# A change to a kernel

A Trainium2 kernel in raw Bass. Each change is traced through the code before it is run; then its result is given, and at the end why.

## The inputs

From the reference program:

~~~python
D_MODEL = 1024
BATCH = 1
SEQ = 512
DEPTH = 2
GRID_W = 64
CTX_LEN = 256
FOUR_GROUPS = 4
FOUR_GC = D_MODEL // 8
FOUR_WIDTH = FOUR_GROUPS * FOUR_GC
NA_HEADS = 8
NA_HEAD_DIM = D_MODEL // 16
NA_WIDTH = NA_HEADS * NA_HEAD_DIM
NA_WIN_ROWS = 8
NA_WIN_COLS = 16
POOL_SIZES = (2, 4, 8, 16)
POOL_GC = D_MODEL // len(POOL_SIZES)
MLP_HIDDEN = 4 * D_MODEL
N_MOD = 6
RMS_EPS = 1e-6
N_EVEN = (DEPTH + 1) // 2
N_ODD = DEPTH // 2
DEPTH_2 = 1
ATTN_HEAD_DIM = 64
ATTN_Q_HEADS = 16
ATTN_KV_HEADS = 2
ATTN_GROUP = ATTN_Q_HEADS // ATTN_KV_HEADS
ATTN_WIDTH = ATTN_Q_HEADS * ATTN_HEAD_DIM
ATTN_KV_WIDTH = ATTN_KV_HEADS * ATTN_HEAD_DIM
WINDOW = 128
ATTN_BLOCK = 128
HGRN_EXPAND = 128
HGRN_HEADS = D_MODEL // HGRN_EXPAND
HGRN_K = HGRN_EXPAND
HGRN_V = D_MODEL // HGRN_HEADS
HGRN_KEY_WIDTH = HGRN_HEADS * HGRN_K
HGRN_WIDTH = HGRN_HEADS * HGRN_V
CHUNK = 64
FFN_HIDDEN = -(-(8 * D_MODEL) // (3 * 256)) * 256
EPS = 1e-6
NEG_INF = -1e30
IN_WIDTH = sum(IN_SPLITS)
def setup_inputs(seed=0):
    out = dict(first_inputs(seed))
    for name, value in second_inputs(seed + 1).items():
        if name != "x":
            out[name + "_2"] = value
    return out
def setup_inputs(seed=0):
    import zlib
    import numpy as np
    out = dict(_drawn_inputs(seed))
    spreads = {}
    factors = {'norm1_g': 5.946,
     'q_norm_g': 8.0,
     'k_norm_g': 8.0,
     'rpb': 8.0,
     'norm_mix_g_2': 4.952,
     'b_in_2': 8.0,
     'attn_sinks_2': 58.927,
     'hgrn_lb_logits_2': 8.0,
     'hgrn_norm_g_2': 8.0,
     'norm_ffn_g_2': 3.247}
    for name, (base, spread) in spreads.items():
        noise = np.random.default_rng([zlib.crc32(name.encode()), seed]).standard_normal(out[name].shape)
        drawn = base * np.exp(spread * noise) if base else spread * noise
        out[name] = __import__('jax').numpy.asarray(drawn.astype(out[name].dtype))
    for name, factor in factors.items():
        out[name] = (out[name] * factor).astype(out[name].dtype)
    return out
~~~

## The kernel

This version passes the check below. Parts that the changes do not touch are left out, as marked.

~~~python
from contextlib import ExitStack
import numpy as np
import concourse.bass as bass
from concourse import mybir
F32 = mybir.dt.float32
F32R = mybir.dt.float32r
ALU = mybir.AluOpType
ACT = mybir.ActivationFunctionType
AX_X = mybir.AxisListType.X
P = 128
D = 1024
KC = D // P
S = 512
L = 256
BC = 256
# ... lines 16 to 18 left out
KB = 1024
NH, DH = 8, 64
ROWS, COLS, WIN = 8, 64, 32
QT, QC = 4, 16
W0 = [0, 8, 24, 32]
TOFF = [16, 8, 8, 0]
TMASK = [0, 1, 1, 2]
FG = 4
# ... lines 27 to 34 left out
NORM = {"x": 0, "ctx": 1, "mlp0": 2, "pool": 3, "mlp1": 4, "mix2": 5, "ffn": 6, "final": 7}
H_FROM = {"mlp0": FIRST["wout"], "pool": FIRST["mlp0"] + 28, "mix2": FIRST["mlp1"] + 28,
          "ffn": FIRST["wout2"], "final": FIRST["ffn"] + 30}
# ... lines 38 to 48 stand in the diff
HG_HEADS = 8
def build_program(nc, t):
    es = ExitStack()
    with es:
        def sem(name):
            return es.enter_context(nc.semaphore(name))
        base = 16512
        def at(name, shape, dt, offset):
            return nc.alloc_sbuf_tensor_at(name, shape, dt, offset=base + offset)
        o = 0
        h = at("h", [P, KC, S], F32, o); o += 16 * KB
# ... lines 60 to 67 stand in the diff
        A = o
        o += 92 * KB
        con = at("con", [P, C_END + 3], F32, o); o += 1568
        vec = at("vec", [P, V_END + 5], F32, o); o += 640
        bmod = at("bmod", [P, 96], F32, o); o += 384
# ... lines 73 to 79 left out
        rc = at("rc", [P, 2, 4], F32, o); o += 32
# ... lines 81 to 86 left out
        qT = at("qT", [P, 4, S], F32, A)
        kT = at("kT", [P, 4, S], F32, A + 8 * KB)
        kcT = at("kcT", [P, 4, L], F32, A + 16 * KB)
        vc = at("vc", [P, 2, S], F32, A + 20 * KB)
        fT = at("fT", [P, 4, S], F32, A + 24 * KB)
        vnat = at("vnat", [P, 4, S], F32, A + 24 * KB)
        vwin = at("vwin", [P, 2 * QT, S], F32, A + 32 * KB)
# ... lines 94 to 117 stand in the diff
        ml = at("ml", [P, KC, S], F32R, A + 48 * KB)
# ... lines 119 to 162 left out
        bank = [nc.alloc_psum_tensor(f"bank{i}", [P, S], F32) for i in range(8)]
        raw_full = [sem(f"raw_full{i}") for i in range(RAW)]
# ... lines 165 to 176 stand in the diff
        t_ready, uhi_ready, ulo_ready = sem("t_ready"), sem("uhi_ready"), sem("ulo_ready")
        gain_ready = sem("gain_ready")
        xhi_ready, xlo_ready, rsb_ready, first_done = sem("xhi_ready"), sem("xlo_ready"), sem("rsb_ready"), sem("first_done")
        ccol_full, ccol_ready = sem("ccol_full"), sem("ccol_ready")
        srow_full, srow_ready = sem("srow_full"), sem("srow_ready")
        ctx_full, ctx_free = sem("ctx_full"), sem("ctx_free")
        vwin_in, tab_in, dft_in, w4_in = (
            sem("vwin_in"), sem("tab_in"), sem("dft_in"), sem("w4_in"))
        hsq_ready, hsum_full, hroot_ready, hrstd_ready = (
            sem("hsq_ready"), sem("hsum_full"), sem("hroot_ready"), sem("hrstd_ready"))
        f_folded, cw_full, cw_ready, y_full, y_ready, four_full, four_hi, four_lo = (
            sem("f_folded"), sem("cw_full"), sem("cw_ready"), sem("y_full"), sem("y_ready"),
            sem("four_full"), sem("four_hi"), sem("four_lo"))
        tm_zero, tm_ready, s_full, smax, p_exp, p_recip, p_norm = (
            sem("tm_zero"), sem("tm_ready"), sem("s_full"), sem("smax"),
            sem("p_exp"), sem("p_recip"), sem("p_norm"))
        pt_full, pt_copied, o_full, o_hi, o_lo = sem("pt_full"), sem("pt_copied"), sem("o_full"), sem("o_hi"), sem("o_lo")
# ... lines 194 to 204 left out
        cum_ready, diff_ready, ex_done, qd_done, kd_done, qb_done, kr_done = (
            sem("cum_ready"), sem("diff_ready"), sem("ex_done"), sem("qd_done"), sem("kd_done"), sem("qb_done"), sem("kr_done"))
        krt_full, krt_copied, att_full, att_done, upd_full, st_done, oh_full = (
            sem("krt_full"), sem("krt_copied"), sem("att_full"), sem("att_done"), sem("upd_full"), sem("st_done"), sem("oh_full"))
        osq_ready, osum_full, oroot_ready, orstd_ready, on_ready, on_gated, yh_ready = (
            sem("osq_ready"), sem("osum_full"), sem("oroot_ready"), sem("orstd_ready"), sem("on_ready"), sem("on_gated"), sem("yh_ready"))
        y_hi, y_lo, m_hi, m_lo = sem("y_hi"), sem("y_lo"), sem("m_hi"), sem("m_lo")
# ... lines 212 to 218 stand in the diff
            return 2 * P if n else P
        ident = con[:, C_ID:C_ID + P]
        ones_h = con[:, C_ONH:C_ONH + P]
        ones_v = con[:, C_ONV:C_ONV + P]
        sel = con[:, C_SEL:C_SEL + 2]
        one_col = con[:, C_ONE:C_ONE + 1]
        eps_col = con[:, C_EPS:C_EPS + 1]
        epsq_col = con[:, C_EPSQ:C_EPSQ + 1]
        def f32(x):
            return x.bitcast(F32)
# ... lines 229 to 234 left out
        def bank_of(b, half):
            return 2 * (b % 2) + half
        def used(b, q=0, per=0):
            return b // 2 + (per // 2) * q if per else b // 2
        def count(b, q=0, per=0):
            return b + per * q if per else b
        def lows(b, quarter=4, q=0, per=0):
            return 4 * b + quarter + 4 * per * q if per else 4 * b + quarter
        def chunks_of(b, per=0):
            return 2 if not per and FIRST["pool"] <= b < FIRST["pool"] + 4 else KC
        def wait_block(eng, b, q=0, per=0):
            eng.wait_ge(bank_full[bank_of(b, 1)], used(b, q, per) + 1)
        HN = [("k", 0), ("k", 1), ("kc", 0), ("k", 2), ("k", 3), ("q", 0), ("q", 1), ("q", 2), ("q", 3), ("kc", 1)]
# ... lines 248 to 261 left out
        def hn_wait_done(eng, i):
            kind, m = HN[i]
            if kind == "kc":
                eng.wait_ge(ctx_free, 3 + m)
# ... lines 266 to 268 left out
        def added(name):
# ... lines 270 to 275 stand in the diff
            return gm[:, 0:2, :].rearrange("p a k -> p (a k)")[:, 2 * k + e:2 * k + e + 1]
# ... lines 277 to 284 stand in the diff
                return uh, ul
# ... lines 286 to 313 left out
        PAIRS = [(hp, w) for hp in range(4) for w in range(QT)]
        def by_column(x, lo, n):
            return x.rearrange("p (r c) -> p r c", c=COLS)[:, :, lo:lo + n]
        block = es.enter_context(nc.Block())
        @block.sync
        def _(sp):
            def load(b, src, q=0, per=0, nk=KC):
                if per or b >= RAW:
                    sp.wait_ge(split_hi, lows(b - RAW, 4, q, per))
                    sp.wait_ge(split_lo, lows(b - RAW, 4, q, per))
                sp.dma_start(raw[:, b % RAW, 0:nk, :], src).then_inc(raw_full[b % RAW], 16)
            def load_mod(m, q=0, per=0):
                if m < 2 and not per:
# ... lines 327 to 344 stand in the diff
                    sp.dma_start(ctxT[:], t["ctxT"]).then_inc(ctx_in, 16)
            for b in range(2, 4):
                load(b, t["w_in"][b])
            for b in range(8):
# ... lines 349 to 353 left out
                if b == 2:
                    for bi in range(4):
                        sp.wait_ge(bank_free[bi], 1)
                    for w in range(QT):
                        for j in range(ROWS):
                            sp.dma_start(vwin[32 * (j % 4):32 * (j % 4) + 32, 2 * w + j // 4, :],
                                         vnat[64 * (j % 2) + W0[w]:64 * (j % 2) + W0[w] + WIN, j // 2, :])\
# ... lines 361 to 383 stand in the diff
                if n == 4:
                    sp.wait_ge(ccol_full, 1)
                load(m0 + n, (t["w1_0"] if n % 8 < 4 else t["w2_0"])[4 * (n // 8) + n % 4])
# ... lines 387 to 438 left out
        def _(act):
            def split(b, q=0, per=0, part=None):
                s = b % RAW
                nk = chunks_of(b, per)
                if part == 1:
                    act.activation(wh[:, b % 2, nk // 2:nk], raw[:, s, nk // 2:nk], ACT.Copy).then_inc(split_hi, 4)
                    return
                act.wait_ge(raw_full[s], 16 * (b // RAW + 1) + 16 * (per // RAW) * q if per else 16 * (b // RAW + 1))
                slot, c = place(b, per)
                if (per or b >= 2) and not c:
                    act.wait_ge(bank_full[bank_of(b, 1)], used(b, q, per))
                if 2 <= b < 4:
                    act.wait_ge(ctx_full, b - 1)
                if part == 0:
                    act.activation(wh[:, b % 2, 0:nk // 2], raw[:, s, 0:nk // 2], ACT.Copy)
                    return
                act.activation(wh[:, slot, c:c + nk], raw[:, s, 0:nk], ACT.Copy).then_inc(split_hi, 4)
# ... lines 456 to 474 left out
                        plain_highs(name, (k,))
# ... lines 476 to 482 stand in the diff
                    if name in EARLY and k in (4, 5):
                        split(THIRD[name], part=k - 4)
# ... lines 485 to 488 left out
                        ins = act.activation(hi[:, k, :], tt[:, k % 2, 0:n], ACT.Identity, bias=shift(k))
# ... lines 490 to 500 stand in the diff
                act.activation(modrow[:, u % 2, :], bank[4 + u % 2][:, 0:2 * P], ACT.Copy).then_inc(rows_copied, 1)
            def squares_ctx(ks):
                for k in ks:
# ... lines 504 to 509 stand in the diff
                if k == 3:
                    split(1)
# ... lines 512 to 532 left out
            for b in range(8):
# ... lines 534 to 541 left out
                for half in range(2):
# ... lines 543 to 553 left out
                    if b >= 6:
# ... lines 555 to 557 left out
                        act.activation(fT[:, 2 * (b - 6) + half, :], bank[bi][:], ACT.Copy).then_inc(bank_free[bi], 1)
            def y_copy(g):
# ... lines 560 to 572 stand in the diff
                    act.wait_ge(smax, 2 * i + e + 1)
                    act.activation(x, x, ACT.Exp, scale=-1.0, bias=stat[:, 3 + 10 * (i % 2), e:e + 1],
                                   accum_out=stat[:, 7 + 10 * (i % 2), e:e + 1]).then_inc(p_exp, 1)
            def copy_pt(i):
                if i >= 2:
                    act.wait_ge(o_full, i - 1)
                for e in range(2):
                    act.wait_ge(pt_full, 2 * i + e + 1)
# ... lines 581 to 593 stand in the diff
# ... lines 594 to 838 left out
        def _(pool):
            def split(b, q=0, per=0):
                pool.wait_ge(split_hi, lows(b, 4, q, per))
                nk = chunks_of(b, per)
                slot, c = place(b, per)
                for k in range(0, nk, 2):
                    pool.tensor_tensor(wl[:, slot, c + k:c + k + 2], raw[:, b % RAW, k:k + 2], f32(wh[:, slot, c + k:c + k + 2]), ALU.subtract).then_inc(split_lo, 8 // nk)
# ... lines 846 to 860 left out
            for k in range(1, KC):
                pool.wait_ge(sq_ready, KC + k + 1)
                if k > 1:
                    pool.wait_ge(c_added, k - 1)
                pool.tensor_tensor(sqc[:, k, :], sqc[:, k - 1, :], sqc[:, k, :], ALU.add).then_inc(c_added, 1)
# ... lines 866 to 899 stand in the diff
# ... lines 900 to 936 left out
        def _(pe):
# ... lines 938 to 941 left out
            def product(b, xh, xl, q=0, per=0, nk=KC, ready=None, after=None):
                if per:
                    pe.wait_ge(split_lo, lows(b, 4, q, per))
                order = [(k, half) for k in range(nk) for half in range(2)] if ready else [(k, half) for half in range(2) for k in range(nk)]
                for k, half in order:
                    bi = bank_of(b, half)
                    if k == 0 and (per or b >= 2):
                        pe.wait_ge(bank_free[bi], used(b, q, per))
                    if ready and not half:
                        ready(k)
                    if not per and not half and k % 2 == 0:
                        pe.wait_ge(split_lo, lows(b, 4 if k + 2 == nk else k // 2 + 1))
                    w = slice(P * half, P * half + P)
                    last = passes(bank[bi][:], wh[:, b % 2, k, w], wl[:, b % 2, k, w], xh[:, k, :], xl[:, k, :], k == 0, k == nk - 1)
                    if k == nk - 1:
                        last.then_inc(bank_full[bi], 1)
                        if after:
                            after(half)
# ... lines 960 to 977 left out
            def keep_clock(n):
                for _ in range(n):
                    pe.matmul(bank[5][:, 0:P], ident, ident, start=True, stop=True)
            def rows(out, src, first, last):
                for a in range(S // P):
                    ins = pe.matmul(out[32 * a:32 * a + 32, 0:P], ones_v[:, 0:32], src[:, P * a:P * a + P], start=first, stop=last, skip_group_check=True)
                return ins
# ... lines 985 to 1002 left out
            def pool_sum():
# ... lines 1004 to 1007 left out
                pe.wait_ge(sq_ready, 8 * i + 8)
# ... lines 1009 to 1011 left out
            def norm_spread(name, n=S):
# ... lines 1013 to 1030 stand in the diff
                        norm_sum(name)
# ... lines 1032 to 1035 left out
            def silu_rows():
                for k in range(KC):
# ... lines 1038 to 1049 stand in the diff
                for a in range(L // P):
                    last = pe.matmul(bank[6][:, a:a + 1], sqc[:, KC - 1, P * a:P * a + P], ones_v[:, 0:1], start=(a == 0), stop=(a == L // P - 1), skip_group_check=True)
# ... lines 1052 to 1060 left out
            def first_columns(u):
                pe.wait_ge(rows_copied, u + 1)
                for e in range(2):
                    last = pe.matmul(bank[4 + u % 2][:, 2 * P + 2 * e:2 * P + 2 * e + 2], modrow[:, u % 2, P * e:P * e + P], sel, start=True, stop=True)
                last.then_inc(mod0_full, 1)
# ... lines 1066 to 1080 left out
            def head_sum(i):
                pe.wait_ge(hsq_ready, i + 1)
                if i:
# ... lines 1084 to 1095 stand in the diff
                first_rows(u)
# ... lines 1097 to 1112 left out
            norm_spread("ctx", L)
            for b, k in ((0, 7), (1, 4), (1, 5), (1, 6), (1, 7)):
                chunk_products(b, k)
            pe.wait_ge(ulo_ready, 16)
            def beside(b):
                def after(half):
                    if (b, half) in HN_AFTER:
                        head_sum(HN_AFTER[b, half])
                return after
# ... lines 1122 to 1127 left out
            for b in range(2, 8):
                if b < 4:
                    pe.wait_ge(ctx_free, b - 1)
                    for half in range(2):
                        w = slice(P * half, P * half + P)
                        for k in range(KC):
                            if not half and k % 2 == 0:
                                pe.wait_ge(split_lo, lows(b, k // 2 + 1))
                            last = passes(bank[2 + b][:, L * half:L * half + L], wh[:, b % 2, k, w], wl[:, b % 2, k, w], uch[:, k, :], ucl[:, k, :], k == 0, k == KC - 1)
# ... lines 1137 to 1203 stand in the diff
                        pe.wait_ge(pt_copied, 2 * (i - 1) + e + 1)
# ... lines 1205 to 1207 left out
            def values(i):
# ... lines 1209 to 1214 stand in the diff
                for c in range(4):
                    for e in range(2):
                        hd = slice(64 * (2 * hp + e), 64 * (2 * hp + e) + 64)
# ... lines 1218 to 1220 left out
            for i in range(len(PAIRS) + 3):
                if i < len(PAIRS):
                    scores(i)
                if i >= 3:
# ... lines 1225 to 1230 stand in the diff
                pe.wait_ge(mcol_ready, (8, MODS)[layer])
# ... lines 1232 to 1242 left out
                    shift_columns(0)
# ... lines 1244 to 1250 stand in the diff
                def group(q, first=False):
                    for j in range(8):
# ... lines 1253 to 1256 left out
                        else:
                            product(b0 + j, ah, al, q, 8,
                                    ready=(lambda k: pe.wait_ge(a_lo, SQ0 + 32 * layer + k + 1 + 8 * q)) if j == 4 else None)
# ... lines 1260 to 1476 left out
        def _(dve):
            def norm_factor(name, n=S):
                i, c = NORM[name], n // P
                dve.wait_ge(root_ready, i + 1)
# ... lines 1481 to 1487 stand in the diff
                dve.wait_ge(mod0_full, u + 1)
                b = bmod[:, u:u + 9:8].rearrange("p (e a) -> p e a", a=1)
                dve.tensor_tensor(mx[:, u], bank[4 + u % 2][:, 2 * P:2 * P + 4].rearrange("p (e a) -> p e a", a=2), b.to_broadcast([P, 2, 2]), ALU.add).then_inc(mod0_ready, 1)
                dve.wait_ge(mod0_ready, u + 1)
# ... lines 1492 to 1494 left out
            def norm(name, src, gain, shift, hi, lo, n=S):
                i, rms = FULL[name], norm_banks(name)[1]
# ... lines 1497 to 1538 left out
            def mod_dot(m, q=0, per=0):
                part, col = mod_part(m), mdot[:, m % 2]
                dve.wait_ge(mraw_full[m % 2], 16 * (m // 2 + 1) + 8 * per * q if per else 16 * (m // 2 + 1))
                for a in range(2):
                    dve.tensor_tensor_reduce(part[:, a], part[:, a], csilb[:], 1.0, 0.0, ALU.mult, ALU.add, col[:, a:a + 1]).then_inc(mdot_done, 1)
                mod_summed(dve, m, q, per)
                c = 16 + 2 * m
                if per:
                    c = c + 2 * per * q
                    out, b = modc[:, bass.ds(c, 2)], bmod[:, bass.ds(c, 2)]
# ... lines 1549 to 1555 stand in the diff
            dve.tensor_copy(csilp[:, :, 0:2], csil[:]).then_inc(csilp_ready, 1)
            for i in range(2):
# ... lines 1558 to 1569 stand in the diff
            norm("ctx", ctxT, lambda k: gain_x(k, 1), lambda k: mx[:, k, 0, 1:2], uch, ucl, L)
            def hn_scale(i):
                src, free, out = hn_place(i)
                dve.wait_ge(hroot_ready, i + 1)
                dve.reciprocal(tt[:, i % 2], tt[:, i % 2]).then_inc(hrstd_ready, 1)
# ... lines 1575 to 1582 left out
            for m in range(MOD_EARLY):
                mod_dot(m)
            for b in range(3, 8):
# ... lines 1586 to 1610 stand in the diff
                dve.reciprocal(stat[:, 9 + 10 * (i % 2), :], stat[:, 7 + 10 * (i % 2), :]).then_inc(p_recip, 1)
# ... lines 1612 to 1615 left out
            def o_low(hp):
                dve.wait_ge(o_hi, hp + 1)
                for w in range(QT):
                    out = by_column(ul[:, 4 + hp, :], QC * w, QC)
                    src = bank[2 + hp % 2][:, P * w:P * w + P].rearrange("p (r c) -> p r c", c=QC)
# ... lines 1621 to 1632 stand in the diff
                dve.wait_ge(bank_full[bi], used(b, q, per) + 1)
                if gate is None:
                    ins = dve.tensor_tensor(h[:, m, :], bank[bi][:], h[:, m, :], ALU.add)
# ... lines 1636 to 1643 stand in the diff
# ... lines 1644 to 1962 left out
    rows, cols = w.shape
# ... lines 1964 to 1999 left out
    gate, up = (i[n][0].reshape(D, 11, 1, BC) for n in ("w_ffn_gate_2", "w_ffn_up_2"))
    t["w_gu"] = blocks(np.concatenate([gate, up], axis=2).reshape(D, 22 * BC))
    down = np.zeros((3 * D, D), f)
# ... lines 2003 to 2021 left out
    up, down = np.cos(ang[:S // 2]), -np.sin(ang[:S // 2])
    down[0] = np.cos(ang[S // 2])
# ... lines 2024 to 2064 left out
~~~

## The check

Each version is built for the chip and then run in the instruction-level simulator with its race detector on. The run must end, and the outputs must be finite and agree with the reference within bounds. A version can fail by a data race, a semaphore race, a deadlock, NaN or inf, wrong values, a read of memory that it has not written, or a refusal by the build. The simulator fills memory that was never written with NaN and refuses most reads of bytes that still belong to an earlier tile.

## Change 1, to the kernel above

~~~diff
--- before.py
+++ after.py
@@ -38,11 +38,11 @@
 FULL = {"x": 0, "ctx": 1, "mlp0": 2, "mlp1": 3, "mix2": 4, "ffn": 5, "final": 6}
 PLAIN = {"mlp0": 0, "pool": 1, "mlp1": 2, "mix2": 3, "ffn": 4}
 EARLY = {"mlp0": 0, "mlp1": 1, "mix2": 2, "ffn": 3}
-COLUMNS = ("x", "ctx", "pool")
+COLUMNS = ("ctx", "pool")
 THIRD = {"mlp0": FIRST["mlp0"] + 2, "mlp1": FIRST["mlp1"] + 2, "mix2": FIRST["aq"] + 2, "ffn": FIRST["ffn"] + 2}
 MOD0, MODS = 12, 40
 DOTS0 = ((12,), (13,), (14,), (15,), (16, 17), (18, 19), (20,), (21,))
-MOD_EARLY, MOD_MID = 6, 10
+MOD_EARLY = 10
 C_ID, C_ONH, C_ONE, C_EPS, C_EPSQ, C_ONV, C_SEL, C_END = 0, 128, 256, 257, 258, 259, 387, 389
 V_G1, V_G2, V_QG, V_KG, V_MIX, V_FFN, V_FIN, V_PS, V_HG, V_BQ, V_BK, V_BGA, V_BGB, V_BHQ, V_BHF, V_BHG, V_LB, V_SINK, V_END = (
     0, 16, 32, 33, 34, 42, 50, 58, 66, 74, 82, 83, 91, 99, 107, 115, 123, 139, 155)
@@ -60,8 +60,7 @@
         uh = at("uh", [P, KC, S], F32R, o); o += 16 * KB
         ul = at("ul", [P, KC, S], F32R, o); o += 16 * KB
         sqx = at("sqx", [P, KC, S], F32, 32 * KB)
-        mmid0 = at("mmid0", [P, 2, D], F32, 24 * KB)
-        mmid1 = at("mmid1", [P, 2, D], F32, 40 * KB)
+        RAW0, WH0, WL0 = o, o + 32 * KB, o + 48 * KB
         raw = at("raw", [P, RAW, KC, BC], F32, o); o += 32 * KB
         wh = at("wh", [P, 2, KC, BC], F32R, o); o += 16 * KB
         wl = at("wl", [P, 2, KC, BC], F32R, o); o += 16 * KB
@@ -94,24 +93,25 @@
         mraw = at("mraw", [P, 2, 2, D], F32, A + 48 * KB)
         tab = at("tab", [P, NH * ROWS, 48], F32, A + 48 * KB)
         tm = at("tm", [P, 2, 2, S], F32, A + 60 * KB)
-        cs = at("cs", [P, 2 * P], F32, A + 60 * KB)
-        w4 = at("w4", [P, FG, P], F32, A + 61 * KB)
+        cs = at("cs", [P, 2 * P], F32, A + 78 * KB)
+        w4 = at("w4", [P, FG, P], F32, A + 76 * KB)
         uch = at("uch", [P, KC, L], F32R, A + 72 * KB)
         ucl = at("ucl", [P, KC, L], F32R, A + 64 * KB)
-        dftc = at("dftc", [P, 2, S], F32, A + 64 * KB)
-        dfts = at("dfts", [P, 2, S], F32, A + 68 * KB)
-        ff = at("ff", [P, FG, 2, S // 2], F32, A + 72 * KB)
+        dftc = at("dftc", [P, 2, S], F32, RAW0 + 16 * KB)
+        dfts = at("dfts", [P, 2, S], F32, RAW0 + 20 * KB)
+        ff = at("ff", [P, 2, 2, S // 2], F32, RAW0 + 24 * KB)
         sc = at("sc", [P, 3, 2, S], F32, A + 68 * KB)
         pT = at("pT", [P, 2, 2, S], F32, A + 80 * KB)
         sq = at("sq", [P, 2, S], F32, A + 80 * KB)
         tt = at("tt", [P, 2, S], F32, A + 84 * KB)
-        ysb = at("ysb", [P, 2, 4, P], F32, A + 80 * KB)
-        cw = at("cw", [P, FG, 2 * P], F32, A + 84 * KB)
+        ysb = at("ysb", [P, 2, 4, P], F32, WL0 + 8 * KB)
+        cw = at("cw", [P, FG, 2 * P], F32, WH0 + 8 * KB)
         sqs0 = at("sqs0", [P, S], F32, A + 88 * KB)
         sqs1 = at("sqs1", [P, S], F32, A + 72 * KB)
-        mask = at("mask", [P, 3, 256], F32, A + 24 * KB)
+        mask = at("mask", [P, 3, 256], F32, RAW0 + 28 * KB)
         csilb = at("csilb", [P, D], F32, A + 88 * KB)
         rrow = at("rrow", [P, 2, P], F32, A + 74 * KB)
+        xrow = at("xrow", [P, 2, P], F32, A + 73 * KB)
         ah = at("ah", [P, KC, S], F32R, A)
         al = at("al", [P, KC, S], F32R, A + 16 * KB)
         mh = at("mh", [P, KC, S], F32R, A + 32 * KB)
@@ -165,12 +165,12 @@
         split_hi, split_lo = sem("split_hi"), sem("split_lo")
         bank_full = [sem(f"bank_full{i}") for i in range(4)]
         bank_free = [sem(f"bank_free{i}") for i in range(4)]
-        c_in, const_in, x_in, ctx_in = sem("c_in"), sem("const_in"), [sem(f"x_in{i}") for i in range(2)], sem("ctx_in")
+        c_in, const_in, vec_in, x_in, ctx_in = sem("c_in"), sem("const_in"), sem("vec_in"), [sem(f"x_in{i}") for i in range(2)], sem("ctx_in")
         modf_in = [sem(f"modf_in{i}") for i in range(8)]
         mraw_full = [sem(f"mraw_full{i}") for i in range(2)]
         mdot_done, mcol_ready, crow_full, crow_ready = sem("mdot_done"), sem("mcol_ready"), sem("crow_full"), sem("crow_ready")
-        csil_ready, csilp_zero, csilp_ready, x_added, c_added, rows_full, rows_copied, mod0_full, mod0_ready, gx_ready = (
-            sem("csil_ready"), sem("csilp_zero"), sem("csilp_ready"), sem("x_added"), sem("c_added"), sem("rows_full"), sem("rows_copied"),
+        csil_ready, csilp_zero, csilp_ready, c_added, rows_full, rows_copied, mod0_full, mod0_ready, gx_ready = (
+            sem("csil_ready"), sem("csilp_zero"), sem("csilp_ready"), sem("c_added"), sem("rows_full"), sem("rows_copied"),
             sem("mod0_full"), sem("mod0_ready"), sem("gx_ready"))
         sq_summed, sq_ready, sq_added, sum_full, root_ready, rstd_ready, rms_full = (
             sem("sq_summed"), sem("sq_ready"), sem("sq_added"), sem("sum_full"), sem("root_ready"), sem("rstd_ready"), sem("rms_full"))
@@ -212,7 +212,10 @@
         gs_ready, gz_ready, zv_ready, z_hi, z_lo, out_ready = (
             sem("gs_ready"), sem("gz_ready"), sem("zv_ready"), sem("z_hi"), sem("z_lo"), sem("out_ready"))
         out_done = sem("out_done")
-        S_BANKS = [(4, 5), (0, 1)]
+        S_BANKS = (4, 5, 0)
+        def s_bank(i, e):
+            return bank[S_BANKS[(2 * i + e) % 3]]
+        Y_STEP = {2: 0, 6: 1, 10: 2, 14: 3}
         S2_BANKS = [(4, 5), (2, 3)]
         ITEMS2 = [(c, n) for c in range(KC) for n in range(4)]
         def keys2(n):
@@ -270,6 +273,8 @@
             return 6 * (NORM[name] - 2 - (NORM[name] > NORM["mlp1"]))
         def norm_sqs(name):
             return sqs0 if name == "ctx" else sqs1
+        def norm_row(name):
+            return xrow if name == "x" else rrow
         def norm_banks(name):
             return bank[6], bank[7]
         def gain_x(k, e):
@@ -277,8 +282,6 @@
         def mod_summed(eng, m, q=0, per=0):
             eng.wait_ge(mdot_done, 2 * (m + 1) + 2 * per * q if per else 2 * (m + 1))
         def mod_part(m):
-            if MOD_EARLY <= m < MOD_MID:
-                return (mmid0, mmid1)[m % 2][:]
             return mraw[:, m % 2]
         def plain(name):
             if name == "pool":
@@ -327,18 +330,17 @@
                     sp.wait_ge(mod0_full, 8)
                 else:
                     mod_summed(sp, m - 2, q, per)
-                if m == MOD_EARLY:
-                    wait_block(sp, 7)
                 sp.dma_start(mod_part(m), t["w_modr"][count(m, q, per)]).then_inc(mraw_full[m % 2], 16)
             sp.dma_start(craw[:], t["c_cols"]).then_inc(c_in, 16)
             sp.dma_start(con[:, 0:C_END], t["consts"]).then_inc(const_in, 16)
-            sp.dma_start(vec[:, 0:V_END], t["vecs"]).then_inc(const_in, 16)
-            sp.dma_start(bmod[:], t["b_mod"]).then_inc(const_in, 16)
             for i in range(2):
                 sp.dma_start(h[:, 4 * i:4 * i + 4, :], t["xT"][:, 4 * i:4 * i + 4, :]).then_inc(x_in[i], 16)
-            load(0, t["w_in"][0])
+            sp.dma_start(vec[:, 0:V_END], t["vecs"]).then_inc(vec_in, 16)
+            sp.dma_start(bmod[:], t["b_mod"]).then_inc(vec_in, 16)
             for i in range(8):
                 sp.dma_start(modf[:, i], t["w_modf"][i]).then_inc(modf_in[i], 16)
+                if i == 0:
+                    load(0, t["w_in"][0])
                 if i == 3:
                     load(1, t["w_in"][1])
                 if i == 5:
@@ -361,23 +363,27 @@
                               .then_inc(vwin_in, 16)
                 if b == 5:
                     sp.wait_ge(ctx_full, 4)
-                    sp.dma_start(dftc[:], t["dftc"]).then_inc(dft_in, 16)
-                    sp.dma_start(dfts[:], t["dfts"]).then_inc(dft_in, 16)
-                    mod_summed(sp, MOD_EARLY - 1)
                     sp.dma_start(cs[:], t["cs"]).then_inc(w4_in, 16)
                     sp.dma_start(w4[:], t["w4"]).then_inc(w4_in, 16)
+                    mod_summed(sp, MOD_EARLY - 1)
                     for c in range(QC):
                         sp.dma_start(tab[c::QC], t["rpb"][:, :, QC - 1 - c:QC - 1 - c + 48]).then_inc(tab_in, 16)
             load(9, t["w_out"][1])
-            for m in range(MOD_EARLY, MOD_MID):
-                load_mod(m)
-            sp.wait_ge(y_full, FG)
+            sp.wait_ge(split_hi, lows(6))
+            sp.wait_ge(split_lo, lows(6))
+            sp.dma_start(dftc[:], t["dftc"]).then_inc(dft_in, 16)
+            sp.dma_start(dfts[:], t["dfts"]).then_inc(dft_in, 16)
+            sp.wait_ge(split_hi, lows(7))
+            sp.wait_ge(split_lo, lows(7))
             sp.dma_start(mask[:], t["mask"]).then_inc(tab_in, 16)
-            for b in range(10, 12):
-                load(b, t["w_out"][b - 8])
             sp.wait_ge(smax, 2 * len(PAIRS))
-            for m in range(MOD_MID, MOD0 + 2):
-                load_mod(m)
+            load_mod(10)
+            load_mod(11)
+            sp.wait_ge(four_full, FG)
+            load(10, t["w_out"][2])
+            load(11, t["w_out"][3])
+            load_mod(12)
+            load_mod(13)
             m0 = FIRST["mlp0"]
             after_block = {4: (14,), 5: (15,), 6: (16,), 7: (17,), 8: (18, 19), 9: (20,), 10: (21, 22), 11: (23,), 12: (24,), 13: (25,), 14: (26,), 15: (27,)}
             for n in range(16):
@@ -476,7 +482,7 @@
             def root(name, n=S):
                 i = NORM[name]
                 act.wait_ge(sum_full, i + 1)
-                out, c = (rrow[:, 0, :], P) if name not in COLUMNS else (rc[:, 0, 0:n // P], n // P)
+                out, c = (norm_row(name)[:, 0, :], P) if name not in COLUMNS else (rc[:, 0, 0:n // P], n // P)
                 act.activation(out, norm_banks(name)[0][:, 0:c], ACT.Sqrt, bias=eps_col, scale=P / D).then_inc(root_ready, 1)
             def highs(name, shift, hi, n=S):
                 for k in range(KC):
@@ -490,11 +496,11 @@
                     ins.then_inc(uhi_ready, 1)
             act.wait_ge(c_in, 16)
             act.activation(csil[:], craw[:], ACT.Silu).then_inc(csil_ready, 1)
-            act.wait_ge(const_in, 48)
+            act.wait_ge(const_in, 16)
+            act.activation(rc[:, 0, 0:1], eps_col, ACT.Sqrt)
             for k in range(KC):
                 h_wait(act, "x", k)
                 act.activation(sqx[:, k, :], h[:, k, :], ACT.Square).then_inc(sq_ready, 1)
-            split(0)
             root("x")
             def rows_out(u):
                 act.wait_ge(rows_full, u + 1)
@@ -504,6 +510,7 @@
                     h_wait(act, "ctx", k)
                     act.activation(sqc[:, k, :], ctxT[:, k, :], ACT.Square).then_inc(sq_ready, 1)
             rows_out(0)
+            split(0)
             for k in range(KC):
                 act.wait_ge(t_ready, k + 1)
                 act.activation(uh[:, k, :], tt[:, k % 2, :], ACT.Identity, bias=mx[:, k, 0, 0:1]).then_inc(uhi_ready, 1)
@@ -560,13 +567,10 @@
                 act.wait_ge(y_full, g + 1)
                 if g >= 2:
                     act.wait_ge(four_full, g - 1)
-                act.activation(ysb[:, g % 2], bank[6 + g % 2][:].rearrange("p (a n) -> p a n", a=4), ACT.Copy).then_inc(y_ready, 1)
-            y_copy(0)
-            for g in range(FG):
-                if g < FG - 1:
-                    y_copy(g + 1)
+                act.activation(ysb[:, g % 2], bank[1][:].rearrange("p (a n) -> p a n", a=4), ACT.Copy).then_inc(y_ready, 1)
+            def four_high(g):
                 act.wait_ge(four_full, g + 1)
-                act.activation(uh[:, g, :], bank[4 + g % 2][:], ACT.Copy).then_inc(four_hi, 1)
+                act.activation(uh[:, g, :], bank[1][:], ACT.Copy).then_inc(four_hi, 1)
             def exp(i):
                 for e in range(2):
                     x = sc[:, i % 3, e, :]
@@ -581,13 +585,15 @@
                     act.activation(pT[:, i % 2, e, :], bank[6 + e][:], ACT.Copy).then_inc(pt_copied, 1)
             def o_high(hp):
                 act.wait_ge(o_full, 4 * hp + 4)
-                if hp == 0:
-                    mod_summed(act, MOD_MID - 1)
                 act.activation(uh[:, 4 + hp, :].rearrange("p (r w c) -> p w r c", r=ROWS, c=QC),
                                bank[2 + hp % 2][:].rearrange("p (w r c) -> p w r c", r=ROWS, c=QC), ACT.Copy).then_inc(o_hi, 1)
             for i in range(len(PAIRS) + 2):
+                if i - 3 in Y_STEP:
+                    four_high(Y_STEP[i - 3])
                 if i >= 2:
                     copy_pt(i - 2)
+                if i in Y_STEP:
+                    y_copy(Y_STEP[i])
                 if i < len(PAIRS):
                     exp(i)
                 if i >= 7 and i % 4 == 3:
@@ -866,34 +872,40 @@
             def fold(g):
                 b = 6 + g // 2
                 pool.wait_ge(bank_free[bank_of(b, g % 2)], used(b) + 1)
+                if g >= 2:
+                    pool.wait_ge(y_full, g - 1)
                 up, down = fT[:, g, 1:256], fT[:, g, 511:256:-1]
-                pool.tensor_copy(ff[:, g, 0, 0:1], fT[:, g, 0:1])
-                pool.tensor_tensor(ff[:, g, 0, 1:256], up, down, ALU.add)
-                pool.tensor_tensor(ff[:, g, 1, 1:256], up, down, ALU.subtract).then_inc(f_folded, 1)
-            for b in range(2, 9):
-                split(b)
-                if b == 7:
-                    pool.wait_ge(ctx_free, 4)
-                    pool.memset(ff[:, :, 1, 0:1], 0.0)
-                    fold(0)
-                    fold(1)
-            fold(2)
-            fold(3)
-            pool.wait_ge(cw_ready, 2)
-            pool.memset(tm[:, 0], 0.0).then_inc(tm_zero, 1)
-            pool.wait_ge(tm_zero, 1)
-            pool.wait_ge(tab_in, 16 * 17)
-            for i, (hp, w) in enumerate(PAIRS):
-                if i == 1:
-                    pool.wait_ge(four_full, 4)
-                    pool.memset(tm[:, 1], 0.0).then_inc(tm_zero, 1)
-                    pool.wait_ge(tm_zero, 2)
+                pool.tensor_copy(ff[:, g % 2, 0, 0:1], fT[:, g, 0:1])
+                pool.tensor_tensor(ff[:, g % 2, 0, 1:256], up, down, ALU.add)
+                pool.tensor_tensor(ff[:, g % 2, 1, 1:256], up, down, ALU.subtract).then_inc(f_folded, 1)
+            def bias_table(i):
+                w = PAIRS[i][1]
                 for e in range(2):
+                    hd = 2 * PAIRS[i][0] + e
                     if i >= 2:
                         pool.wait_ge(smax, 2 * (i - 2) + e + 1)
                     pool.tensor_tensor(tm[:, i % 2, e, 0:256].rearrange("p (j c) -> p j c", c=WIN),
-                                       tab[:, ROWS * (2 * hp + e):ROWS * (2 * hp + e) + ROWS, TOFF[w]:TOFF[w] + WIN],
+                                       tab[:, ROWS * hd:ROWS * hd + ROWS, TOFF[w]:TOFF[w] + WIN],
                                        mask[:, TMASK[w], :].rearrange("p (j c) -> p j c", c=WIN), ALU.add).then_inc(tm_ready, 1)
+            for b in range(2, 8):
+                split(b)
+            pool.wait_ge(split_lo, lows(7))
+            pool.memset(ff[:, :, 1, 0:1], 0.0)
+            fold(0)
+            pool.wait_ge(ctx_full, 4)
+            mod_summed(pool, MOD_EARLY - 1)
+            pool.memset(tm[:, 0], 0.0).then_inc(tm_zero, 1)
+            pool.memset(tm[:, 1], 0.0).then_inc(tm_zero, 1)
+            pool.wait_ge(tm_zero, 2)
+            pool.wait_ge(tab_in, 16 * 17)
+            bias_table(0)
+            bias_table(1)
+            fold(1)
+            split(8)
+            for i in range(2, len(PAIRS)):
+                bias_table(i)
+                if i in (5, 9):
+                    fold(2 + (i - 5) // 4)
             for b in range(8, 12):
                 split(b + 1)
                 if b > 8:
@@ -1013,18 +1025,16 @@
                 i, rms = NORM[name], norm_banks(name)[1]
                 pe.wait_ge(rstd_ready, i + 1)
                 for a in range(n // P):
-                    if name not in ("x", "ctx"):
-                        last = pe.matmul(rms[:, P * a:P * a + P], ident[:, 32 * a:32 * a + 1].to_broadcast([P, P]), rrow[:, 1, :], start=True, stop=True)
+                    if name != "ctx":
+                        last = pe.matmul(rms[:, P * a:P * a + P], ident[:, 32 * a:32 * a + 1].to_broadcast([P, P]), norm_row(name)[:, 1, :], start=True, stop=True)
                     else:
                         last = pe.matmul(rms[:, P * a:P * a + P], rc[:, 1, a:a + 1].to_broadcast([P, P]), ident, start=True, stop=True)
                 last.then_inc(rms_full, 1)
             def normalise(name, n=S):
                 norm_sum(name, n)
-                if name not in ("x", "ctx"):
-                    keep_clock(2)
+                keep_clock(2)
                 norm_spread(name, n)
-                if name not in ("x", "ctx"):
-                    keep_clock(8)
+                keep_clock(8)
             def first_product(name, b):
                 def ready(k):
                     if k == 2:
@@ -1038,12 +1048,14 @@
                     last = pe.matmul(bank[k // 4][:, P * (k % 4):P * (k % 4) + P], csil[:, k, 0:1].to_broadcast([P, P]), ident, start=True, stop=True)
                     if k % 4 == 3:
                         last.then_inc(crow_full, 1)
-            pe.wait_ge(const_in, 48)
+            pe.wait_ge(const_in, 16)
             pe.wait_ge(csil_ready, 1)
             def sum_x():
-                pe.wait_ge(x_added, KC - 1)
-                for a in range(S // P):
-                    last = pe.matmul(bank[6][:, a:a + 1], sqx[:, KC - 1, P * a:P * a + P], ones_v[:, 0:1], start=(a == 0), stop=(a == S // P - 1), skip_group_check=True)
+                for k in range(KC):
+                    pe.wait_ge(sq_ready, k + 1)
+                    last = rows(bank[6], sqx[:, k], k == 0, k == KC - 1)
+                    if k % 2 == 0:
+                        keep_clock(1)
                 last.then_inc(sum_full, 1)
             def sum_ctx():
                 pe.wait_ge(c_added, KC - 1)
@@ -1084,12 +1096,14 @@
                     pe.wait_ge(hroot_ready, i)
                 pe.matmul(bank[6][:], ones_h, sq[:, i % 2], start=True, stop=True).then_inc(hsum_full, 1)
             silu_rows()
-            keep_clock(22)
+            keep_clock(16)
             pe.wait_ge(csilp_ready, 1)
             sum_x()
             first_rows(0)
+            keep_clock(3)
+            first_columns(0)
             norm_spread("x")
-            first_columns(0)
+            keep_clock(6)
             first_rows(1)
             first_columns(1)
             for u in (2, 3, 4):
@@ -1137,67 +1151,63 @@
                     last.then_inc(ctx_full, 1)
                     beside(b)(-1)
                 product(b, uh, ul, after=beside(b))
-            pe.wait_ge(w4_in, 32)
-            pe.wait_ge(ctx_free, 4)
-            for g in range(FG):
-                for a in range(2):
-                    last = pe.matmul(bank[4 + g // 2][:, 2 * P * (g % 2) + P * a:2 * P * (g % 2) + P * a + P], cs[:, P * a:P * a + P], w4[:, g, :], start=True, stop=True)
-                if g % 2:
-                    last.then_inc(cw_full, 1)
+            def channel_tables(i):
+                pe.wait_ge(cw_ready, i) if i else pe.wait_ge(w4_in, 32)
+                if i == 0:
+                    pe.wait_ge(bank_free[bank_of(6, 1)], used(6) + 1)
+                for g in (2 * i, 2 * i + 1):
+                    for a in range(2):
+                        last = pe.matmul(bank[1][:, 2 * P * (g % 2) + P * a:2 * P * (g % 2) + P * a + P], cs[:, P * a:P * a + P], w4[:, g, :], start=True, stop=True)
+                last.then_inc(cw_full, 1)
             def fourier_y(g):
                 if g == 0:
-                    pe.wait_ge(bank_free[bank_of(7, 0)], used(7) + 1)
-                    pe.wait_ge(bank_free[bank_of(7, 1)], used(7) + 1)
                     pe.wait_ge(cw_ready, 2)
-                    pe.wait_ge(hroot_ready, 10)
-                if g >= 2:
-                    pe.wait_ge(y_ready, g - 1)
+                else:
+                    pe.wait_ge(four_lo, g)
                 pe.wait_ge(f_folded, g + 1)
-                y = bank[6 + g % 2]
                 for part in range(2):
                     for a in range(2):
                         o = 2 * P * part + P * a
-                        last = pe.matmul(y[:, o:o + P], ff[:, g, part, P * a:P * a + P], cw[:, g, P * part:P * part + P], start=True, stop=True)
+                        last = pe.matmul(bank[1][:, o:o + P], ff[:, g % 2, part, P * a:P * a + P], cw[:, g, P * part:P * part + P], start=True, stop=True)
                         if part and not a:
-                            pe.matmul(y[0:1, o:o + P], fT[:, g, 256:257], cw[:, g, 0:P], start=True, stop=True)
+                            pe.matmul(bank[1][0:1, o:o + P], fT[:, g, 256:257], cw[:, g, 0:P], start=True, stop=True)
                 last.then_inc(y_full, 1)
-            def fourier_out(g):
-                if g == 0:
+            def fourier_out(g, part):
+                if part == 0:
                     pe.wait_ge(dft_in, 32)
-                if g >= 2:
-                    pe.wait_ge(four_lo, g - 1)
-                pe.wait_ge(y_ready, g + 1)
-                for a in range(4):
-                    last = pe.matmul(bank[4 + g % 2][:], ysb[:, g % 2, a, :], (dftc if a < 2 else dfts)[:, a % 2, :], start=(a == 0), stop=(a == 3))
-                last.then_inc(four_full, 1)
-            fourier_y(0)
-            for g in range(FG):
-                if g < FG - 1:
-                    fourier_y(g + 1)
-                fourier_out(g)
-                if g == 0:
-                    pe.wait_ge(bank_free[bank_of(6, 0)], used(6) + 1)
+                    pe.wait_ge(y_ready, g + 1)
+                for a in (2 * part, 2 * part + 1):
+                    last = pe.matmul(bank[1][:], ysb[:, g % 2, a, :], (dftc, dfts)[part][:, a % 2, :], start=(a == 0), stop=(a == 3))
+                if part:
+                    last.then_inc(four_full, 1)
+            def fourier_step(i):
+                if i < 2:
+                    channel_tables(i)
+                if i in Y_STEP:
+                    fourier_y(Y_STEP[i])
+                for part in range(2):
+                    if i - 1 - part in Y_STEP:
+                        fourier_out(Y_STEP[i - 1 - part], part)
             def scores(i):
                 hp, w = PAIRS[i]
                 if i == 0:
-                    pe.wait_ge(four_lo, 4)
                     for n in range(len(HN)):
                         hn_wait_done(pe, n)
                 elif i == 1:
-                    for half in range(2):
-                        pe.wait_ge(bank_free[bank_of(6, half)], used(6) + 1)
+                    pe.wait_ge(bank_free[bank_of(6, 0)], used(6) + 1)
+                    pe.wait_ge(smax, 1)
                 else:
-                    pe.wait_ge(smax, 2 * (i - 1))
+                    pe.wait_ge(smax, 2 * i - 1)
                 for e in range(2):
                     r = slice(64 * e, 64 * e + 64)
-                    pe.matmul(bank[S_BANKS[i % 2][e]][:, 0:256], qT[r, hp, P * w:P * w + P], by_column(kT[r, hp, :], W0[w], WIN), start=True, stop=True)
+                    pe.matmul(s_bank(i, e)[:, 0:256], qT[r, hp, P * w:P * w + P], by_column(kT[r, hp, :], W0[w], WIN), start=True, stop=True)
                 for e in range(2):
                     r = slice(64 * e, 64 * e + 64)
-                    last = pe.matmul(bank[S_BANKS[i % 2][e]][:, 256:512], qT[r, hp, P * w:P * w + P], kcT[r, hp, :], start=True, stop=True)
+                    last = pe.matmul(s_bank(i, e)[:, 256:512], qT[r, hp, P * w:P * w + P], kcT[r, hp, :], start=True, stop=True)
                 last.then_inc(s_full, 1)
             def turn(i):
                 if i == 0:
-                    pe.wait_ge(y_ready, FG)
+                    pe.wait_ge(hroot_ready, len(HN))
                 for e in range(2):
                     pe.wait_ge(p_norm, 2 * i + e + 1)
                     if i:
@@ -1209,6 +1219,8 @@
                 hp, w = PAIRS[i]
                 if i == 0:
                     pe.wait_ge(vwin_in, 16 * 32)
+                    for half in range(2):
+                        pe.wait_ge(bank_free[bank_of(7, half)], used(7) + 1)
                 if w == 0 and hp >= 2:
                     pe.wait_ge(o_lo, hp - 1)
                 pe.wait_ge(pt_copied, 2 * i + 2)
@@ -1225,6 +1237,7 @@
                     values(i - 3)
                 if 2 <= i < len(PAIRS) + 2:
                     turn(i - 2)
+                fourier_step(i)
             pe.wait_ge(p_norm, 2 * len(PAIRS))
             def shift_rows(b, layer):
                 pe.wait_ge(raw_full[b % RAW], 16 * (b // RAW + 1))
@@ -1244,7 +1257,7 @@
             for b in range(8, 12):
                 if b == 11:
                     shift_rows(FIRST["mlp0"], 0)
-                product(b, uh, ul, ready=(lambda k: pe.wait_ge(o_lo, max(k - 3, 1))) if b == 8 else None,
+                product(b, uh, ul, ready=(lambda k: pe.wait_ge(four_lo, k + 1) if k < 4 else pe.wait_ge(o_lo, k - 3)) if b == 8 else None,
                         after=lambda half: behind(b, half))
             def mlp(layer):
                 b0, i = FIRST[f"mlp{layer}"], NORM[f"mlp{layer}"]
@@ -1481,7 +1494,7 @@
                 if i:
                     dve.wait_ge(rms_full, FULL.get(name, i))
                 if name not in COLUMNS:
-                    dve.reciprocal(rrow[:, 1, :], rrow[:, 0, :]).then_inc(rstd_ready, 1)
+                    dve.reciprocal(norm_row(name)[:, 1, :], norm_row(name)[:, 0, :]).then_inc(rstd_ready, 1)
                 else:
                     dve.reciprocal(rc[:, 1, 0:c], rc[:, 0, 0:c]).then_inc(rstd_ready, 1)
             def columns_ready(u):
@@ -1549,7 +1562,7 @@
                 else:
                     out, b = modc[:, c:c + 2], bmod[:, c:c + 2]
                 dve.tensor_tensor(out, col, b, ALU.add).then_inc(mcol_ready, 1)
-            dve.wait_ge(const_in, 48)
+            dve.wait_ge(const_in, 16)
             dve.memset(csilp[:], 0.0).then_inc(csilp_zero, 1)
             dve.wait_ge(csilp_zero, 1)
             dve.wait_ge(csil_ready, 1)
@@ -1558,12 +1571,8 @@
                 dve.wait_ge(crow_full, i + 1)
                 dve.tensor_copy(csilb[:, S * i:S * i + S], bank[i][:]).then_inc(crow_ready, 1)
             dve.wait_ge(crow_ready, 2)
-            for k in range(1, KC):
-                dve.wait_ge(sq_ready, k + 1)
-                if k > 1:
-                    dve.wait_ge(x_added, k - 1)
-                dve.tensor_tensor(sqx[:, k, :], sqx[:, k - 1, :], sqx[:, k, :], ALU.add).then_inc(x_added, 1)
             norm_factor("x")
+            dve.wait_ge(vec_in, 32)
             columns_ready(0)
             norm("x", h, lambda k: gain_x(k, 0), lambda k: mx[:, k, 0, 0:1], uh, ul)
             norm_factor("ctx", L)
@@ -1586,25 +1595,19 @@
                 for half in (-1, 0, 1):
                     if (b, half) in HN_AFTER:
                         hn_scale(HN_AFTER[b, half])
-            for a in range(2):
+            def channel_copy(a):
                 dve.wait_ge(cw_full, a + 1)
-                dve.tensor_copy(cw[:, 2 * a:2 * a + 2, :].rearrange("p a n -> p (a n)"), bank[4 + a][:]).then_inc(cw_ready, 1)
-            mod_dot(MOD_EARLY)
-            mod_dot(MOD_EARLY + 1)
-            for g in range(FG):
+                dve.tensor_copy(cw[:, 2 * a:2 * a + 2, :].rearrange("p a n -> p (a n)"), bank[1][:]).then_inc(cw_ready, 1)
+            def four_low(g):
                 dve.wait_ge(four_hi, g + 1)
-                dve.tensor_tensor(ul[:, g, :], bank[4 + g % 2][:], f32(uh[:, g, :]), ALU.subtract).then_inc(four_lo, 1)
-                if g < 2:
-                    mod_dot(MOD_EARLY + 2 + g)
+                dve.tensor_tensor(ul[:, g, :], bank[1][:], f32(uh[:, g, :]), ALU.subtract).then_inc(four_lo, 1)
             def row_max(i):
                 dve.wait_ge(s_full, i + 1)
                 if i >= 3:
                     dve.wait_ge(pt_full, 2 * (i - 2))
-                else:
-                    dve.wait_ge(four_full, 4)
                 for e in range(2):
                     dve.wait_ge(tm_ready, 2 * i + e + 1)
-                    dve.tensor_tensor_reduce(sc[:, i % 3, e, :], bank[S_BANKS[i % 2][e]][:], tm[:, i % 2, e, :], -1.0, 3e38, ALU.add, ALU.min,
+                    dve.tensor_tensor_reduce(sc[:, i % 3, e, :], s_bank(i, e)[:], tm[:, i % 2, e, :], -1.0, 3e38, ALU.add, ALU.min,
                                              stat[:, 3 + 10 * (i % 2), e:e + 1]).then_inc(smax, 1)
             def normalise(i):
                 dve.wait_ge(p_exp, 2 * i + 2)
@@ -1621,12 +1624,19 @@
                     last = dve.tensor_tensor(out, src, by_column(f32(uh[:, 4 + hp, :]), QC * w, QC), ALU.subtract)
                 last.then_inc(o_lo, 1)
             for i in range(len(PAIRS) + 1):
+                if i == 2:
+                    channel_copy(1)
                 if i < len(PAIRS):
                     row_max(i)
+                if i == 1:
+                    channel_copy(0)
                 if i >= 1:
                     normalise(i - 1)
+                if i - 3 in Y_STEP:
+                    four_low(Y_STEP[i - 3])
                 if i >= 8 and i % 4 == 0:
                     o_low(i // 4 - 2)
+            four_low(3)
             o_low(3)
             def add_to_h(b, m, gate, q=0, per=0):
                 bi = bank_of(b, m % 2)
@@ -1636,8 +1646,8 @@
                 else:
                     ins = dve.scalar_tensor_tensor(h[:, m, :], bank[bi][:], gate, h[:, m, :], ALU.mult, ALU.add)
                 ins.then_inc(bank_free[bi], 1)
-            mod_dot(MOD_MID)
-            mod_dot(MOD_MID + 1)
+            mod_dot(MOD_EARLY)
+            mod_dot(MOD_EARLY + 1)
             dve.wait_ge(mcol_ready, MOD0)
             for b in range(8, 12):
                 if b == 11:
~~~

### Trace

1. Hunks in order.
 - Constants: "x" leaves `COLUMNS`; `MOD_EARLY` becomes 10 and `MOD_MID` goes.
 - Layout: `mmid0/1` go; `dftc`, `dfts`, `ff`, `mask` move into `raw` slots 2 and 3; `cw` into `wh` slot 1; `ysb` into `wl` slot 1; `cs`, `w4` to A+78 and A+76 KiB; `xrow` is new.
 - Semaphores: `vec_in` is added, `x_added` dropped. Score banks become (4, 5, 0), and `Y_STEP` is new.
 - SP: constant and vector loads split; dft, mask, `load(10)`, `load(11)` and modulation loads reordered.
 - ACT: dummy Sqrt; `split(0)` later; `y_copy` and `four_high` read bank 1 inside the attention loop.
 - Pool: folds and `split(8)` interleaved with `bias_table`.
 - PE: x sum by rows; channel tables, `fourier_y`, `fourier_out` all in bank 1, stepped inside the loop; new `ready` for block 8.
 - DVE: `channel_copy` and `four_low` in the loop, `four_low(3)` after it.

2. Raw slots. `raw` is 32 KiB and each slot 8*256*4 = 8 KiB, so there are 4 slots. `dftc` and `dfts` fill slot 2 (block 6); `ff` (4 KiB) and `mask` (3 KiB) sit in slot 3 (block 7). SP waits `lows(6)` = 28 on both split counters before the dft loads and `lows(7)` = 32 before the mask. Pool waits `split_lo` 32 before the memset of `ff`. Reloading slots 2 and 3 waits `smax` 32 (all mask reads are then over) and `four_full` 4 (all dft and `ff` reads). These orders hold.

3. Does `cw` overwrite weights still in use? It fills 4 KiB of `wh` slot 1, last used by block 7. `channel_copy(0)` waits `cw_full` 1, raised by a matmul issued after `product(7)`; the Trainium skill's TensorE page states that matmuls start and complete in program order. `ysb` follows `y_full` likewise. Where ACT issues `split(9)`, which rewrites slot 1, is left out; nothing is rested on it.

4. `cs` and `w4` lie at A+76..79 KiB, inside `sc` slot 2 (A+76..80). `row_max(2)` is its first writer, and on DVE it follows `channel_copy(1)`, which waits `cw_full` 2, after the last read of those tables. Closed by the line `if i == 2: channel_copy(1)`.

5. Score banks by hand. i=0: 4, 5. i=1: 0, 4. i=2: 5, 0. i=3: 4, 5. For i=1, bank 4 needs `smax` 1 and bank 0 needs block 6's half 0 copied; both are waited. In general a pair reuses uses 2i-3 and 2i-2, freed at `smax` 2i-2 and 2i-1; the wait is `2 * i - 1`. Correct for the last trip too: i=15 waits 29.

6. Deadlock in the stepped pipeline? PE step 0 runs `channel_tables(0)`. DVE copies it after `row_max(1)`, whose scores PE issues at step 1 before `channel_tables(1)` waits `cw_ready` 1. DVE i=2 copies table 1; PE step 2 then runs `fourier_y(0)`. ACT i=2 copies y; PE steps 3 and 4 run the two output halves; ACT and DVE i=5 evacuate; PE step 6 waits `four_lo` 1. Pool's `fold(2)` after table 5 needs `y_full` 1 and `fold(3)` after table 9 needs `y_full` 2, from steps 2 and 6. Last group: y at step 14, outputs at 15 and 16, `four_high(3)` at ACT i=17, which the `range(18)` reaches. No cycle is seen.

7. Inside the loop bank 1 is handed on properly: `fourier_y(g)` waits `four_lo` g, and `fourier_out` waits `y_ready`. The remaining question is its hand-over to block 8, whose banks are 0 and 1. `product(8, ...)` waits `bank_free[1]` at `used(8)` = 4, but that count was reached when block 6's half 1 was copied to `fT`, as `channel_tables(0)` itself waits `used(6) + 1` = 4. So that wait does not cover the Fourier use of bank 1.

8. With `ready` set the order is (0,0), (0,1), (1,0), ... At k=0, half 0, `ready(0)` waits `four_lo` >= 1 only. Then (0,1) writes `bank[1]` with start. `four_lo` 4 is waited only at k=3, so halves 1 of k=0, 1 and 2 come before it.

9. Does something earlier order that write after `four_low(3)`? On DVE the tail is: i=16 `normalise(15)`, `o_low(2)`, then `four_low(3)`, which reads `bank[1][:]`. PE's `p_norm` 32 comes from `normalise(15)`, before it. `values(15)` waits `pt_copied` 32, from ACT i=17's `copy_pt(15)`, after `four_high(3)`. That orders the ACT read of bank 1, but only signals `four_hi` to DVE. `values(12)` waits `o_lo` 2, from `o_low(1)`. The `split_lo` waits for block 8 come from Pool's early split. None implies `four_lo` 4.

10. So after `four_high(3)`, PE may go through `values(15)` into block 8 while DVE is in `o_low(2)` or `four_low(3)`. PE write and DVE read of bank 1 on all quadrants are unordered; the PSUM page gives this as a bank collision, and the data may also be lost. Before the change banks 0 and 1 served only scores at that point, and `p_norm` 32 covered them. Lines around `shift_rows` and `behind` are left out; the printed waits do not close the gap.

11. Other places, briefly. `product(8)` on bank 0 is covered by `p_norm` 32, behind the last `smax`. Banks 2 and 3 for `values` wait block 7's copies. `load_mod(10)` and `(11)` overwrite `tab` and `tm` after `smax` 32. `vec_in` is waited by DVE before `columns_ready(0)`; other readers of `vec` are left out.

12. Weighing: only the hand-over of bank 1 from `four_low(3)` to block 8's second half is unordered in the printed lines. A detector that follows semaphore order should report it whatever the timing, and before any value is compared. The forecast is a data race.

Verdict before the run: it fails with a data race (chance of passing: 14 in 100).

### Result

The version failed with a data race.

~~~text
PsumBankConflict: PSUM bank conflict (core 0): PE WRITE(bank1) and the earlier DVE READ(bank1) both use PSUM bank 1, partitions 0-31, and nothing orders them: the earlier instruction is DVE instruction #266 and engine PE is only synchronized with DVE instructions through #261.
Prior Instruction I-13003 : DVE TensorTensor wait:S[four_hi]>=4 out=[dt.float32r@ul_51_set+1536:[[4096, 128], [1, 512]]] in=[dt.float32@bank1_set:[[512, 128], [1, 512]], dt.float32@uh_50_set+1536:[[4096, 128], [1, 512]]] op=AluOpType.subtract  update:S[four_lo]++1
Current Instruction I-5149 :  PE Matmult wait:S[bank_free1]>=4 out=[dt.float32@bank1_set:[[512, 128], [1, 512]]] in=[dt.float32r@uh_50_set:[[4096, 128], [1, 512]], dt.float32r@wh_54_set+128:[[4096, 128], [1, 128]]] start_tensor_calc=True stop_tensor_calc=False tile_size=(128, 128) tile_position=(0, 0) 
~~~

## Trying a fix

Steps 7 to 10 found it: DVE #266 is `four_low(3)`, the PE matmul block 8's k=0, half 1. Counting back over four `o_low(2)` subtractions, #261 ends `normalise(15)`, the `p_norm` 32 order. `bank_free1` 4 is block 6's; `ready(0)` must wait `four_lo` 4.

~~~diff
--- before.py
+++ after.py
@@ -1258,5 +1258,5 @@
                 if b == 11:
                     shift_rows(FIRST["mlp0"], 0)
-                product(b, uh, ul, ready=(lambda k: pe.wait_ge(four_lo, k + 1) if k < 4 else pe.wait_ge(o_lo, k - 3)) if b == 8 else None,
+                product(b, uh, ul, ready=(lambda k: pe.wait_ge(four_lo, 4) if k < 4 else pe.wait_ge(o_lo, k - 3)) if b == 8 else None,
                         after=lambda half: behind(b, half))
             def mlp(layer):
~~~

`ready(0)` now holds both halves of block 8 until `four_low(3)` has read bank 1. No cycle arises: that subtraction needs `four_hi` 4, whose producers precede block 8, and `o_low(2)` needs only `o_hi` 3. Banks 2 and 3 for block 9 stay covered by `o_lo` 4 at k=7. The remaining risk is a later fault hidden so far, likely around the left-out `split(9)` or shift lines; a pass is favoured. Chance of passing: 86 in 100.

The patched version passed the check.

The pass confirms that the new wait orders `four_low(3)` before block 8's first write of bank 1, with no deadlock (not run on a chip). It cures the fault. Half 0 of k=0, in bank 0, now waits for `four_lo` 4 too, so its overlap with the last Fourier subtraction is given up. The rest of the change stays. That #261 raises `p_norm` rests on left-out lines. The printed code shows no second place to mend.

## Why change 1 failed

The deciding rule, from the Trainium skill's PSUM page, is that TensorE and VectorE must not use one bank and quadrant together; a chip would risk a collision error and wrong data.

In the earlier kernel the Fourier results used banks 4 and 5, and `scores(0)` waited for all four `four_lo` counts. After that, banks 0 and 1 held only scores, and the last `p_norm` wait covered their reads.

The trace in hindsight. Steps 7 to 10 decided it, and they hold: the stale `bank_free` count, the wait for one group at k=0, and `four_low(3)` after `normalise(15)`.

Step 3 left open where ACT issues `split(9)`, since those lines are omitted. The failing run does not settle it: it stopped at bank 1. The patched version's pass shows no race there, but not where the line stands. The remark in step 10 on `shift_rows` and `behind` also rested on omitted lines; the message confirms that nothing there ordered the pair.

To carry over. When a PSUM bank gets a new user between two products, recheck the next product's free count: it may already be met by the older user. Where that count is met too early, some other order must place another engine's last use of the bank before the product's first write; here the per-chunk wait on operands did not.
